# Transformer block with modulated norms, feed-forward layers, S5 and gated linear attention

A Trainium2 kernel in raw Bass, and a series of changes to it. Each change is traced through the code, then its result is given.

Each engine runs its own instruction stream, and counted semaphores order them. SyncE loads weight units into a ring of four slots, Pool splits each unit into a high and a low part, and TensorE forms each product with such a unit from three partial products in one of four PSUM slots of two banks. ScalarE and VectorE evacuate the slots, raise `slot_read`, and build the norms, the activations and their high and low parts `h_hi`, `h_lo`, `act_hi` and `act_lo`. Each feed-forward layer walks 22 tiles as five looped segments of four tiles and a tail of two; during the first layer VectorE also accumulates the modulation columns `mod`. The squares for the next norm are issued by ScalarE and summed by VectorE inside the tail segment.

## The inputs

The reference program's inputs, by name, type and shape:

~~~text
x: float32 [1, 512, 1024]
c: float32 [1, 1024]
ctx: float32 [1, 256, 1024]
c_ctx: float32 [1024]
ada_w: float32 [1, 1024, 9216]
ada_b: float32 [1, 9216]
ffn1_norm: float32 [1, 1024]
ffn1_w_gate: float32 [1, 1024, 2816]
ffn1_w_up: float32 [1, 1024, 2816]
ffn1_w_down: float32 [1, 2816, 1024]
mix_norm: float32 [1, 1024]
w_in: float32 [1, 1024, 4128]
s5_lambda_re: float32 [1, 2, 32, 64]
s5_lambda_im: float32 [1, 2, 32, 64]
s5_log_dt: float32 [1, 2, 32]
s5_b_re: float32 [1, 2, 32, 64, 16]
s5_b_im: float32 [1, 2, 32, 64, 16]
s5_c_re: float32 [1, 2, 32, 16, 64]
s5_c_im: float32 [1, 2, 32, 16, 64]
s5_d: float32 [1, 512]
s5_glu_w: float32 [1, 512, 512]
s5_glu_b: float32 [1, 512]
s5_out: float32 [1, 512, 1024]
gla_gate_up: float32 [1, 2, 16, 256]
gla_gate_b: float32 [1, 2, 256]
gla_norm: float32 [1, 512]
gla_out: float32 [1, 512, 1024]
w_o: float32 [1, 1024, 1024]
ffn2_norm: float32 [1, 1024]
ffn2_w_gate: float32 [1, 1024, 2816]
ffn2_w_up: float32 [1, 1024, 2816]
ffn2_w_down: float32 [1, 2816, 1024]
final_norm: float32 [1024]
~~~

## The kernel

This version passes the check below. Parts that the changes do not touch are left out, as marked.

~~~python
from contextlib import ExitStack
import math
import numpy as np
import concourse.bass as bass
from concourse import mybir
F32 = mybir.dt.float32
F32R = mybir.dt.float32r
I32 = mybir.dt.int32
ALU = mybir.AluOpType
ACT = mybir.ActivationFunctionType
AX = mybir.AxisListType
P = 128
D = 1024
KD = D // P
FF = 2816
NL, NC = 512, 256
NT = NL + NC
EPS = 1e-6
G, GC, SP5 = 32, 16, 64
W5 = G * GC
NDIR = 2
DG = NDIR * G
CH = 8
NCH = NT // CH
LCH = NL // CH
HEADS, DK, DV = 4, 64, 128
KEY, VAL = HEADS * DK, HEADS * DV
RANK = 16
LC = 64
GRID_W = 64
ROWS = NL // GRID_W
C_U, C_Q, C_K, C_V, C_R, C_G = 0, 512, 768, 1024, 1536, 2048
C_GA, C_GB = 2080, 3104
SEG = 4
NSEG = FF // P // SEG
TAIL = FF // P - NSEG * SEG
SLOTS = 4
FFN_UNITS = NSEG * (2 * SEG + 4) + 2 * TAIL + 4
FFN_JOBS = NSEG * (2 * SEG + KD) + 2 * TAIL + KD
ADA_START = 3
ADA_RING = 4
JSEG = 2 * SEG + KD
USEG = 2 * SEG + 4
UNIT, JOB = {}, {}
def _number(table, parts):
    n = 0
    for name, count in parts:
        table[name] = n
        n += count
    table["end"] = n
# ... lines 51 to 56 left out
NADA = 9 * KD
# ... lines 58 to 71 left out
TWO_PI = 2 * math.pi
# ... lines 73 to 75 left out
ROUND = 12582912.0
PI_MAX = 3.1415925
def build(nc, a, out):
    b_scr = nc.dram_tensor("b_scr", [DG, P, P], F32).ap()
    c_scr = nc.dram_tensor("c_scr", [P, DG, 9, GC], F32).ap()
    k_scr = nc.dram_tensor("k_scr", [GC, G, 15, GC], F32).ap()
    x_scr = nc.dram_tensor("x_scr", [P, KD, NL], F32).ap()
    g_scr = nc.dram_tensor("g_scr", [P, 2 * KD, NL], F32).ap()
    base = (nc.sbuf_base + 63) // 64 * 64
    top = [base]
    def place(name, shape, dt, at=None):
        size = int(np.prod(shape[1:])) * 4
        off = top[0] if at is None else at
        t = nc.alloc_sbuf_tensor_at(name, shape, dt, offset=off)
        if at is None:
            top[0] += (size + 63) // 64 * 64
        assert off + size <= nc.sbuf_usable_end, (name, off + size)
        return t
    KB = 1024
# ... lines 95 to 130 left out
    def mix(name, shape, dt=F32):
        size = int(np.prod(shape[1:])) * 4
        t = place(name, shape, dt, at=m[0])
        m[0] += (size + 63) // 64 * 64
        return t
# ... lines 136 to 202 left out
    ps = nc.alloc_psum_tensor("ps", [P, 8, 512], F32)
    def lat(j):
        return ps[:, 2 * (j % 4), :]
    def ctx_(j):
        return ps[:, 2 * (j % 4) + 1, :]
    def both(j, n):
        return ps[:, 2 * (j % 4):2 * (j % 4) + 2, 0:n]
    def ada_cols(j, c0=0):
        return lat(j)[:, c0:c0 + 2 * KD].rearrange("p (t v) -> p t v", v=2)
    ADA_COL = 384
    class Seg:
        def __init__(self, jobs, tiles):
            self.jobs, self.down0 = jobs, 2 * tiles
        def gu(self, v):
            return self.jobs + v
        def down(self, k):
            return self.jobs + self.down0 + k
    with ExitStack() as es:
        def sem(name):
            return es.enter_context(nc.semaphore(name))
# ... lines 223 to 232 left out
        silu_c = sem("silu_c")
        cols_ok = sem("cols_ok")
        act_hi_ok = sem("act_hi_ok")
        act_lo_ok = sem("act_lo_ok")
        sq_ok = sem("sq_ok")
        ssq_ok = sem("ssq_ok")
# ... lines 239 to 241 left out
        h_hi_ok = sem("h_hi_ok")
        h_ok = sem("h_ok")
        dve_own = sem("dve_own")
        act_own = sem("act_own")
# ... lines 246 to 290 left out
        def wait_read(eng, j):
            if j >= 4:
                eng.wait_ge(slot_read[j % 4], j // 4)
        def was_read(eng, j):
            eng.wait_ge(slot_read[j % 4], j // 4 + 1)
        def is_done(eng, j):
            eng.wait_ge(job_done, j + 1)
        SHIFT, SCALE_, GATE = 0, 1, 2
        @block.sync
        def _(sp):
            def unit(n, src, view):
                s = n % 4 if isinstance(n, int) else None
                sp.wait_ge(w_split, n + 1)
                sp.dma_start(view, src).then_inc(w_here[s], 16)
            def raw(s, k, c):
                return w_raw[:, s, 0:k * c].rearrange("p (k c) -> p k c", k=k)
            def ada_tile(g, k):
                s = k % ADA_RING
                if not isinstance(g, int) or KD * g + k >= ADA_RING:
                    sp.wait_ge(acc_ok, g * 16 + (2 * (k - ADA_RING) + 2))
                sp.dma_start(ada_w[:, s, :], a["ada_w"][0][P * k:P * k + P, bass.ds(g * D, D)])\
                    .then_inc(ada_here[s], 16)
# ... lines 313 to 319 left out
            sp.wait_ge(k_out, 16)
            def ffn(first, pre, with_ada):
                wg, wu, wd = (a[f"{pre}_{w}"][0] for w in ("w_gate", "w_up", "w_down"))
                gu_src = [w.rearrange("(k p) c -> p k c", p=P) for w in (wg, wu)]
                wd_src = wd.rearrange("(k p) c -> p k c", p=P)
                def seg(i, tiles):
                    n = first + i * (2 * SEG + 4)
                    for v in range(2 * tiles):
                        s = (first + v) % 4
                        sp.wait_ge(w_split, n + v + 1)
                        sp.dma_start(raw(s, KD, P), gu_src[v % 2][:, :, bass.ds(i * (SEG * P) + (v // 2) * P, P)])\
                            .then_inc(w_here[s], 16)
                        if with_ada:
                            for k in range(KD * v // (2 * tiles), KD * (v + 1) // (2 * tiles)):
                                ada_tile(i + ADA_START, k)
                    for v in range(4):
                        s = (first + v) % 4
                        sp.wait_ge(w_split, n + 2 * tiles + v + 1)
                        sp.dma_start(raw(s, tiles, 256), wd_src[:, bass.ds(i * SEG, tiles), 256 * v:256 * v + 256])\
                            .then_inc(w_here[s], 16)
                with sp.Fori(0, NSEG) as i:
                    seg(i, SEG)
                seg(NSEG, TAIL)
            ffn(UNIT["ffn1"], "ffn1", True)
            w_in = a["w_in"][0].rearrange("(k p) c -> p k c", p=P)
            def wide(n, c0):
                for q in range(4):
                    unit(n + q, w_in[:, 2 * q:2 * q + 2, c0:c0 + 512], raw((n + q) % 4, 2, 512))
            def tall(n, count, c0, c=P):
                for q in range(count):
                    unit(n + q, w_in[:, :, c0 + q * P:c0 + q * P + c], raw((n + q) % 4, KD, c))
            sp.wait_ge(xn_ok, 2 * KD)
            sp.dma_start(x_scr, x[:, :, 0:NL]).then_inc(x_spilled, 16)
            wide(UNIT["u"], C_U)
            tall(UNIT["glr"], 1, C_G, 2 * RANK)
            tall(UNIT["k"], 2, C_K)
            tall(UNIT["q"], 2, C_Q)
            sp.wait_ge(h_ok, 2 * KD)
            for b in range(8):
                if b >= 3:
                    sp.wait_ge(st_used, b - 2)
                sp.dma_start(stream[:, b % 3, :].rearrange("p (g c) -> p g c", g=8),
                             b_scr[8 * b:8 * b + 8].rearrange("g p c -> p g c")).then_inc(st_here[b % 3], 16)
            tall(UNIT["v"], 4, C_V)
            tall(UNIT["r"], 4, C_R)
            tall(UNIT["ga"], 8, C_GA)
            tall(UNIT["gb"], 8, C_GB)
            is_done(sp, JOB["vt"] + 5)
            for b in range(8):
                if b >= 2:
                    sp.wait_ge(st_used, 8 + b - 1)
                g0 = 4 * b
                for s in range(CH):
                    sp.dma_start(stream2[GC * s:GC * s + GC, b % 2, 0, :, :].rearrange("p g (t c) -> p g t c", c=GC),
                                 k_scr[:, g0:g0 + 4, 7 - s:15 - s, :]).then_inc(st_here[b % 2], 16)
                sp.dma_start(stream2[:, b % 2, 1, :, :].rearrange("p g (t c) -> p g t c", c=GC),
# ... lines 376 to 396 left out
            for q in range(8):
# ... lines 398 to 401 left out
                unit(n, w_o[:, :, P * q:P * q + P], raw(n % 4, KD, P))
            ffn(UNIT["ffn2"], "ffn2", False)
            for t in range(4):
                sp.wait_ge(outc_ok, t + 1)
# ... lines 406 to 409 left out
        def _(pool):
            pool.sem_inc(w_split, 4)
            pool.memset(ident[:, :], 0.0).then_inc(pool_own, 1)
            pool.memset(ones[:, :], 1.0).then_inc(consts, 1)
            pool.memset(eps[:, :], EPS).then_inc(consts, 1)
            pool.memset(halfpi[:, :], math.pi / 2).then_inc(consts, 1)
            pool.wait_ge(pool_own, 1)
            pool.affine_select(out=ident[:, :], in_=ident[:, :], compare_op=ALU.not_equal, fill=1.0, base=0,
                               pattern=[[-1, P]], channel_multiplier=1).then_inc(consts, 1)
            def parts(s, cols, made):
                pool.tensor_scalar(w_hi[:, s, 0:cols], w_raw[:, s, 0:cols], 1.0, 1.0, ALU.mult, ALU.mult)\
                    .then_inc(hi_made, 1)
                pool.wait_ge(hi_made, made)
                pool.tensor_tensor(w_lo[:, s, 0:cols], w_raw[:, s, 0:cols], w_hi[:, s, 0:cols].bitcast(F32),
                                   ALU.subtract).then_inc(w_split, 1)
            def split(n, cols):
                pool.wait_ge(w_here[n % 4], 16 * (n // 4 + 1))
                is_done(pool, last_user(n - 4))
                parts(n % 4, cols, n + 1)
            def ffn(units, jobs):
                with pool.Fori(0, NSEG) as i:
                    for v in range(USEG):
                        n = units + v
                        user = jobs + (v - 4 if v >= 4 and v - 4 < 2 * SEG else 2 * SEG + 2 * v + 1 - JSEG)
                        pool.wait_ge(w_here[n % 4], i * (4 * USEG) + 16 * (n // 4 + 1))
                        pool.wait_ge(job_done, i * JSEG + (user + 1))
                        pool.sem_inc(slot_taken, 1)
                        parts(n % 4, 1024, i * USEG + (n + 1))
                for v in range(2 * TAIL + 4):
                    n = units + NSEG * USEG + v
                    pool.wait_ge(w_here[n % 4], 16 * (n // 4 + 1))
                    is_done(pool, jobs + NSEG * JSEG + (v - 4 if v >= 4 else 2 * v + 1 - KD))
                    parts(n % 4, 1024 if v < 2 * TAIL else TAIL * 256, n + 1)
            pool.wait_ge(k_out, 16)
            ffn(UNIT["ffn1"], JOB["ffn1"])
            n = UNIT["u"]
            while n < UNIT["ffn2"]:
                split(n, 8 * 2 * RANK if n == UNIT["glr"] else 1024)
                if n == UNIT["u"] + 3:
                    pool.wait_ge(h_ok, 2 * KD)
                    pool.memset(zmask[:, :], 1.0).then_inc(pool_own, 1)
                    pool.memset(tri[:, :, :], 1.0).then_inc(pool_own, 1)
                    pool.memset(gate_up[:, :, :], 0.0).then_inc(gla_c, 1)
                    pool.wait_ge(pool_own, 3)
                    pool.memset(zmask[:, 0:NT:LC], 0.0).then_inc(masks_ok, 1)
                    pool.affine_select(out=tri[:, 0, :], in_=tri[:, 0, :], compare_op=ALU.is_ge, fill=0.0, base=0,
                                       pattern=[[1, P]], channel_multiplier=-1).then_inc(masks_ok, 1)
                    pool.affine_select(out=tri[:, 1, :], in_=tri[:, 1, :], compare_op=ALU.is_ge, fill=0.0, base=0,
                                       pattern=[[-1, P]], channel_multiplier=1).then_inc(masks_ok, 1)
                n += 1
            is_done(pool, JOB["wo"] + 5)
            ffn(UNIT["ffn2"], JOB["ffn2"])
        @block.tensor
        def _(pe):
            def split_mm(terms, k_wait=None):
                last = None
                for i, (sh, sl, moving) in enumerate(terms):
                    if k_wait is not None:
                        pe.wait_ge(h_ok, k_wait + i + 1)
                    for q, (st, part) in enumerate(((sl, 0), (sh, 1), (sh, 0))):
                        for mv in moving:
                            last = pe.matmul(mv[2], st, mv[part], start=(i == 0 and q == 0),
                                             stop=(i == len(terms) - 1 and q == 2))
                return last
            def wv(s, k, c):
                return [w[:, s, 0:k * c].rearrange("p (k c) -> p k c", k=k) for w in (w_hi, w_lo)]
            def transpose(o, i):
                return pe.transpose(o, i, ident[0:i.shape[0], 0:i.shape[0]])
            pe.wait_ge(consts, 8)
            pe.wait_ge(small_in, 16 * 20)
            transpose(lat(JOB["vec"])[:, 0:P], vecs[:, :]).then_inc(job_done, 1)
            j = JOB["lam"]
            pe.wait_ge(small_in, 16 * 20)
            transpose(lat(j)[:, 0:DG], lam_in[:, 0, :])
            transpose(lat(j)[:, P:P + 4], gn_in[:, :])
            transpose(lat(j)[:, DG:2 * DG], lam_in[:, 1, :]).then_inc(job_done, 1)
            pe.wait_ge(small_in, 16 * 20)
            for h in range(2):
                j = JOB["ct"] + h
                for t in range(4):
                    last = transpose(lat(j)[:, P * t:P * t + P], c_in[:, 4 * h + t, :, :].rearrange("p r s -> p (r s)"))
                last.then_inc(job_done, 1)
            pe.wait_ge(x_landed, 16 * 6)
            for k in range(KD):
# ... lines 494 to 499 left out
            for b in range(8):
# ... lines 501 to 511 left out
                for g in range(8):
                    o = (lat if g < 4 else ctx_)(j)[0:GC, P * (g % 4):P * (g % 4) + P]
                    last = pe.matmul(o, bb[:, 8 * b + g, :],
                                     cp[:, b % 2, g, lag0:lag0 + 8, :].rearrange("p s c -> p (s c)"),
                                     start=True, stop=True)
                last.then_inc(job_done, 1)
            def ada_sums(cols):
                for t in range(KD):
                    for v in range(2):
                        last = pe.matmul(cols[:, t, v:v + 1], ada_acc[:, v, P * t:P * t + P], ones[:, 0:1],
                                         start=True, stop=True)
                return last
            for g in range(ADA_START):
# ... lines 525 to 528 left out
            def norm_sum(j, n):
                nb = 1 if n == NL else 2
                pe.wait_ge(ssq_ok, norm_count[0] * KD + KD)
                norm_count[0] += 1
                wait_read(pe, j)
                for q in range(nb):
                    c = slice(512 * q, min(512 * q + 512, n))
                    last = pe.matmul((lat, ctx_)[q](j)[:, 0:c.stop - c.start], ones[:, :], ssq[:, c],
                                     start=True, stop=True)
                last.then_inc(job_done, 1)
            norm_count = [0]
            def ffn(units, jobs, n, norms, act_base):
                two = n == NT
                def seg(i, tiles):
                    un = units + i * USEG
                    js = Seg(jobs, tiles)
                    def slot_free(j):
                        pe.wait_ge(slot_read[j % 4], j // 4 + i * (JSEG // 4))
                    for v in range(2 * tiles):
                        s, j = (units + v) % 4, js.gu(v)
                        pe.wait_ge(w_split, un + (v + 5))
                        slot_free(j)
                        if two and v == 2 * tiles - 1:
                            pe.wait_ge(acc_ok, i * 16 + 16 * (ADA_START + 1))
                            ada_sums(ada_cols(j, ADA_COL))
                        wh, wl = wv(s, KD, P)
                        terms = []
                        for k in range(KD):
                            if two:
                                mv = [(h_hi[:, k, 384 * q:384 * q + 384], h_lo[:, k, 384 * q:384 * q + 384],
                                       (lat, ctx_)[q](j)[:, 0:384]) for q in range(2)]
                            else:
                                mv = [(h_hi[:, k, 0:NL], h_lo[:, k, 0:NL], lat(j))]
                            terms.append((wh[:, k, :], wl[:, k, :], mv))
                        split_mm(terms, KD * norms if v == 0 else None).then_inc(job_done, 1)
                    for v in range(4):
                        s = (units + 2 * tiles + v) % 4
                        pe.wait_ge(w_split, un + (2 * tiles + v + 5))
                        if v == 0:
                            pe.wait_ge(act_lo_ok, act_base + tiles + i * SEG)
                        wh, wl = wv(s, tiles, 256)
                        for q in range(2):
                            j = js.down(2 * v + q)
                            slot_free(j)
                            terms = []
                            for k in range(tiles):
                                mv = [(act_hi[:, k, 0:NL], act_lo[:, k, 0:NL], lat(j))]
                                if two:
                                    mv.append((act_hi[:, k, NL:NT], act_lo[:, k, NL:NT], ctx_(j)[:, 0:NC]))
                                terms.append((wh[:, k, P * q:P * q + P], wl[:, k, P * q:P * q + P], mv))
                            split_mm(terms).then_inc(job_done, 1)
                with pe.Fori(0, NSEG) as i:
                    seg(i, SEG)
                seg(NSEG, TAIL)
            norm_sum(JOB["norm0"], NT)
            ffn(UNIT["ffn1"], JOB["ffn1"], NT, 0, 0)
            norm_sum(JOB["norm1"], NT)
            def hview(t, k, cols):
                return t[:, k, :][:, cols]
            def wide_jobs(n, j0, count, cols, rows):
                for t in range(count):
                    j = j0 + t
                    if t == 0:
                        pe.wait_ge(w_split, n + 8)
                    wait_read(pe, j)
                    terms = []
                    for k in range(KD):
                        s = (n + k // 2) % 4
                        mv = [(w_hi[:, s, 512 * (k % 2):512 * (k % 2) + 512], w_lo[:, s, 512 * (k % 2):512 * (k % 2) + 512],
                               lat(j)[0:rows, :])]
                        terms.append((cols(h_hi, k, t), cols(h_lo, k, t), mv))
                    split_mm(terms, KD if t == 0 else None).then_inc(job_done, 1)
            def tall_jobs(n, j0, count, toks, c=P):
                for t in range(count):
                    j = j0 + t
                    pe.wait_ge(w_split, n + t + 5)
                    wait_read(pe, j)
                    wh, wl = wv((n + t) % 4, KD, c)
                    terms = []
                    for k in range(KD):
                        mv = [(h_hi[:, k, 0:NL], h_lo[:, k, 0:NL], lat(j)[0:c, :])]
                        if toks == NT:
                            mv.append((h_hi[:, k, NL:NT], h_lo[:, k, NL:NT], ctx_(j)[0:c, 0:NC]))
                        terms.append((wh[:, k, :], wl[:, k, :], mv))
                    split_mm(terms).then_inc(job_done, 1)
            wide_jobs(UNIT["u"], JOB["u"], CH, lambda h, k, t: h[:, k, t:NT:CH], NCH)
            tall_jobs(UNIT["glr"], JOB["glr"], 1, NT, 2 * RANK)
            tall_jobs(UNIT["k"], JOB["k"], 2, NT)
            tall_jobs(UNIT["q"], JOB["q"], 2, NL)
            for b in range(8):
                j = JOB["ut"] + b
                if b == 0:
                    for s in range(CH - 4, CH):
# ... lines 622 to 627 left out
            for b in range(16):
# ... lines 629 to 635 left out
                for q in range(4):
                    g = (4 * b + q) % G
                    e = (4 * b + q) % 8
                    last = pe.matmul(lat(j)[:, NCH * q:NCH * q + NCH], stream[:, b // 2 % 3, P * e:P * e + P],
                                     ut[:, g, :], start=True, stop=True)
                last.then_inc(job_done, 1)
                if b % 2:
# ... lines 643 to 658 left out
            for b in range(8):
# ... lines 660 to 662 left out
                for q in range(4):
                    g = 4 * b + q
                    o = lat(j)[0:LCH, P * q:P * q + P]
                    c0 = NC // CH
                    pe.matmul(o, ut[:, g, 0:LCH], stream2[:, b % 2, 0, q, :], start=True, stop=False)
                    pe.matmul(o, xs[:, c0 - 1:c0 - 1 + LCH, g], stream2[:, b % 2, 1, q, :], start=False, stop=False)
                    last = pe.matmul(o, hb[:, :, g], stream2[:, b % 2, 2, q, :],
                                     start=False, stop=True)
                last.then_inc(job_done, 1)
                is_done(pe, j)
# ... lines 673 to 683 left out
            for q in range(2):
# ... lines 685 to 687 left out
                for h in range(2):
                    j = JOB["glu"] + 2 * q + h
                    wait_read(pe, j)
                    split_mm([(wh[:, k, P * h:P * h + P], wl[:, k, P * h:P * h + P],
                               [(y_hi[:, k, :], y_lo[:, k, :], lat(j))]) for k in range(4)]).then_inc(job_done, 1)
            pe.wait_ge(small_in, 16 * 22)
            j = JOB["gla"]
            for ti in range(2):
                for d in range(2):
                    p_ = 2 * ti + d
                    wait_read(pe, j)
                    for q in range(2):
                        last = pe.matmul((lat, ctx_)[q](j)[:, 0:384], gate_up[:, d, P * ti:P * ti + P],
                                         glr[:, 384 * q:384 * q + 384], start=True, stop=True)
                    last.then_inc(job_done, 1)
                    j += 1
# ... lines 704 to 711 left out
                    for hp in range(2):
                        wait_read(pe, j)
                        for t in range(4):
                            last = pe.matmul(lat(j)[:, P * t:P * t + P], kz[:, hp, P * t:P * t + P],
                                             e1q[:, P * t:P * t + P], start=True, stop=True)
                        last.then_inc(job_done, 1)
                        j += 1
# ... lines 719 to 734 left out
                for t in range(4):
                    wait_read(pe, j)
                    for hp in range(2):
# ... lines 738 to 742 left out
                        for par in range(2):
                            for d in range(2):
                                last = pe.matmul(lat(j)[64 * par:64 * par + 64, c],
                                                 qz[:, d, hp, P * t + 64 * par:P * t + 64 * par + 64],
                                                 s_st[:, d, 2 * t + par, :], start=False,
                                                 stop=(par == 1 and d == 1), skip_group_check=True)
                    last.then_inc(job_done, 1)
                    j += 1
# ... lines 751 to 759 left out
            for q in range(8):
# ... lines 761 to 764 left out
                for h in range(2):
                    j = JOB["merge"] + 2 * q + h
                    wait_read(pe, j)
                    split_mm([(wh[:, k, P * h:P * h + P], wl[:, k, P * h:P * h + P],
                               [(yh[:, k, :], yl[:, k, :], lat(j))]) for k in range(4)]).then_inc(job_done, 1)
            pe.wait_ge(m_ok, KD)
            for q in range(KD):
# ... lines 772 to 774 left out
                wh, wl = wv(n % 4, KD, P)
                split_mm([(wh[:, k, :], wl[:, k, :], [(m_hi[:, k, :], m_lo[:, k, :], lat(j))])
                          for k in range(KD)]).then_inc(job_done, 1)
            norm_sum(JOB["norm2"], NL)
# ... lines 779 to 789 left out
        def _(act):
            own = [0]
            def link(ins):
                own[0] += 1
                ins.then_inc(act_own, 1)
                act.wait_ge(act_own, own[0])
# ... lines 796 to 798 left out
            for name, n in rows:
                src = a[name]
                while len(src.shape) > 1:
                    src = src.rearrange("a b -> (a b)") if len(src.shape) == 2 else src.rearrange("a b c -> (a b c)")
                act.dma_start(vecs[r0:r0 + n, :], src.rearrange("(r p) -> r p", p=P)).then_inc(small_in, 16)
                r0 += n
            for q, name in enumerate(("s5_lambda_re", "s5_lambda_im")):
                for h in range(2):
                    act.dma_start(lam_in[:, q, SP5 * h:SP5 * h + SP5], a[name][0].rearrange("d g p -> (d g) p"))\
                        .then_inc(small_in, 16)
            act.dma_start(s5t[:, 0, :], a["s5_log_dt"][0].rearrange("d g -> (d g)").partition_broadcast(P))\
                .then_inc(small_in, 16)
            for q, name in enumerate(("s5_c_re", "s5_c_im")):
                act.dma_start(c_in[:, :, q, :], a[name][0].rearrange("d g c p -> (d g c) p")
                              .rearrange("(t r) p -> r t p", r=P)).then_inc(small_in, 16)
            for q, name in enumerate(("s5_b_re", "s5_b_im")):
                act.dma_start(bm[64 * q:64 * q + 64, :, :], a[name][0].rearrange("d g p c -> p (d g) c"))\
                    .then_inc(small_in, 16)
            act.dma_start(gn_in[:, :], a["gla_norm"][0].rearrange("(r p) -> r p", p=P)).then_inc(small_in, 16)
            act.dma_start(dg5[:, :], a["s5_d"][0].rearrange("(g c) -> c g", c=GC),
                          allow_slow_non_contiguous=True).then_inc(small_in, 16)
            j = JOB["vec"]
            is_done(act, j)
            act.activation(vt[:, :], lat(j)[:, 0:P], ACT.Copy).then_inc(slot_read[j % 4], 1)
            was_read(act, j)
            for v, row in enumerate((104, 112)):
                ins = act.activation(cs[:, :, v], vt[:, row:row + 8], ACT.Silu)
            ins.then_inc(silu_c, 1)
# ... lines 827 to 856 left out
            act.dma_start(k_scr, kf[:, :, :, :]).then_inc(k_out, 16)
            act.wait_ge(b_out, 128)
            for s in range(2):
                act.wait_ge(c_out[s], 64)
            act.wait_ge(k_out, 16)
            def norm(q, j, n):
                for k in range(KD):
                    if q == 0:
                        was_read(act, JOB["x"] + k)
                    else:
                        was_read(act, (JOB["ffn1"] + FFN_JOBS - KD, JOB["wo"], JOB["ffn2"] + FFN_JOBS - KD)[q - 1] + k)
                    if k >= 2 or q:
                        act.wait_ge(ssq_ok, KD * q + k - 1)
                    act.activation(silu[:, k % 2, 0:n], x[:, k, 0:n], ACT.Square).then_inc(sq_ok, 1)
                is_done(act, j)
                ins = act.activation(rstd[:, 0:NL], lat(j), ACT.Sqrt, bias=eps[:, :], scale=1.0 / D)
                if n == NT:
                    ins = act.activation(rstd[:, NL:NT], ctx_(j)[:, 0:NC], ACT.Sqrt, bias=eps[:, :], scale=1.0 / D)
                ins.then_inc(slot_read[j % 4], 1)
                if q == 3:
                    return
                act.wait_ge(cols_ok, q + 1)
                for k in range(KD):
                    act.wait_ge(xn_ok, KD * q + k + 1)
                    parts = [(slice(0, NL), 0)] + ([(slice(NL, NT), 1)] if n == NT else [])
                    for c, v in parts:
                        ins = act.activation(h_hi[:, k, c], gu[:, k % 2, c], ACT.Identity,
                                             bias=mod[:, 24 * q + k, v:v + 1])
                    ins.then_inc(h_hi_ok, 1)
            def ffn(jobs, n):
                def seg(i, tiles):
                    js = Seg(jobs, tiles)
                    for f in range(tiles):
                        jg, ju = js.gu(2 * f), js.gu(2 * f + 1)
                        dst, src = silu[:, f % 2, 0:n], lat(jg)
                        if n == NT:
                            dst, src = dst.rearrange("p (b c) -> p b c", b=2), both(jg, 384)
                        act.wait_ge(job_done, (jg + 1) + i * JSEG)
                        act.activation(dst, src, ACT.Silu).then_inc(slot_read[jg % 4], 1)
                        act.wait_ge(slot_read[ju % 4], (ju // 4 + 1) + i * (JSEG // 4))
                        act.activation(act_hi[:, f, 0:n], gu[:, f % 2, 0:n], ACT.Copy).then_inc(act_hi_ok, 1)
                with act.Fori(0, NSEG) as i:
                    seg(i, SEG)
                seg(NSEG, TAIL)
            norm(0, JOB["norm0"], NT)
            ffn(JOB["ffn1"], NT)
            norm(1, JOB["norm1"], NT)
            act.wait_ge(h_ok, 2 * KD)
            for s in range(CH):
                j = JOB["u"] + s
                is_done(act, j)
                act.activation(u_tok[:, :, s, :], lat(j)[0:NCH, :].rearrange("p (g c) -> p g c", c=GC), ACT.Copy)\
                    .then_inc(slot_read[j % 4], 1)
            act.wait_ge(gla_c, 1)
            for d in range(2):
                act.dma_start(gate_up[RANK * d:RANK * d + RANK, d, :], a["gla_gate_up"][0, d]).then_inc(small_in, 16)
            def w_major(t):
                return t.rearrange("p (w r) -> p r w", r=ROWS)
            def row_major(t):
                return t.rearrange("p (r w) -> p r w", w=GRID_W)
            def evac_tokens(j, dst, n, rows, scale=1.0):
                is_done(act, j)
                ins = act.activation(w_major(dst[:, 0:NL]), row_major(lat(j)[0:rows, :]), ACT.Copy, scale=scale)
                if n == NT:
                    ins = act.activation(dst[:, NL:NT], ctx_(j)[0:rows, 0:NC], ACT.Copy)
                ins.then_inc(slot_read[j % 4], 1)
            evac_tokens(JOB["glr"], glr[:, :], NT, 2 * RANK)
            for q in range(2):
                evac_tokens(JOB["k"] + q, kt[:, q, :], NT, P)
# ... lines 926 to 968 left out
            def token_order(t):
                return t.rearrange("p (k t) -> p t k", t=CH)
# ... lines 971 to 1048 left out
        def _(dve):
            own = [0]
            def link(ins):
                own[0] += 1
                ins.then_inc(dve_own, 1)
                dve.wait_ge(dve_own, own[0])
            TT, TS, STT = dve.tensor_tensor, dve.tensor_scalar, dve.scalar_tensor_tensor
# ... lines 1056 to 1064 left out
            dve.tensor_copy(gn[:, :], lat(j)[:, P:P + 4])
            TS(lr, lat(j)[:, 0:DG], -1e-4, None, ALU.min).then_inc(slot_read[j % 4], 1)
            was_read(dve, j)
            dve.wait_ge(s5_act, 1)
# ... lines 1069 to 1111 left out
            def over_c(t, n=GC):
                return t.unsqueeze(2).to_broadcast([P, DG, n])
# ... lines 1114 to 1127 left out
                def power(t, n, rev):
                    w = t[:, 0:n, gs]
                    if rev:
                        w = w[:, ::-1, :]
                    return w.rearrange("p s g -> p g s").unsqueeze(3).to_broadcast([P, 8, n, GC])
                def matrix(t, n):
                    return t[:, gs, :].unsqueeze(2).to_broadcast([P, 8, n, GC])
# ... lines 1135 to 1166 left out
            def ada_add(g, k):
                s = k % ADA_RING
                dve.wait_ge(ada_here[s], g * (16 * KD // ADA_RING) + 16 * (k // ADA_RING + 1))
                for v in range(2):
                    if k == 0:
                        TS(ada_acc[:, v, :], ada_w[:, s, :], cs[:, k, v:v + 1], None, ALU.mult).then_inc(acc_ok, 1)
                    else:
                        dve.wait_ge(acc_ok, g * 16 + (2 * k + v - 1))
                        STT(ada_acc[:, v, :], ada_w[:, s, :], cs[:, k, v:v + 1], ada_acc[:, v, :],
                            ALU.mult, ALU.add).then_inc(acc_ok, 1)
            def ada_bias(cols, t):
                return TT(mod[:, t, :], cols, vt[:, t].unsqueeze(2).to_broadcast([P, KD, 2]), ALU.add)
            def scale_cols(q, g_row):
                STT(amul[:, q, :, :], mod[:, 24 * q + 8:24 * q + 16, :], 1.0,
                    vt[:, g_row:g_row + 8].unsqueeze(2).to_broadcast([P, 8, 2]), ALU.add, ALU.mult).then_inc(cols_ok, 1)
            dve.wait_ge(silu_c, 1)
            for g in range(ADA_START):
# ... lines 1184 to 1195 left out
            def add_square(q, k, n):
                dve.wait_ge(sq_ok, KD * q + k + 1)
                if k == 0:
                    dve.tensor_copy(ssq[:, 0:n], silu[:, 0, 0:n]).then_inc(ssq_ok, 1)
                else:
                    dve.wait_ge(ssq_ok, KD * q + k)
                    TT(ssq[:, 0:n], ssq[:, 0:n], silu[:, k % 2, 0:n], ALU.add).then_inc(ssq_ok, 1)
            def norm(q, j, n):
                was_read(dve, j)
                link(dve.reciprocal(rstd[:, 0:n], rstd[:, 0:n]))
                if q == 3:
                    for k in range(KD):
                        STT(x[:, k, 0:n], x[:, k, 0:n], vt[:, 96 + k:97 + k], rstd[:, 0:n], ALU.mult, ALU.mult)\
                            .then_inc(fin_ok, 1)
                    return
                parts = [(slice(0, NL), 0)] + ([(slice(NL, NT), 1)] if n == NT else [])
                def xn(k):
                    if k >= 2:
                        dve.wait_ge(h_ok, KD * q + k - 1)
                    for c, v in parts:
                        ins = STT(gu[:, k % 2, c], x[:, k, c], amul[:, q, k, v:v + 1], rstd[:, c], ALU.mult, ALU.mult)
                    ins.then_inc(xn_ok, 1)
                xn(0)
                for k in range(KD):
                    if k + 1 < KD:
                        xn(k + 1)
                    dve.wait_ge(xn_ok, KD * q + k + 1)
                    dve.wait_ge(h_hi_ok, KD * q + k + 1)
                    for c, v in parts:
                        ins = STT(h_lo[:, k, c], gu[:, k % 2, c], mod[:, 24 * q + k, v:v + 1],
                                  h_hi[:, k, c].bitcast(F32), ALU.add, ALU.subtract)
                    ins.then_inc(h_ok, 1)
            def ffn(jobs, n, q, act_base):
                def seg(i, tiles):
                    js = Seg(jobs, tiles)
                    def done(j):
                        dve.wait_ge(job_done, (j + 1) + i * JSEG)
                    def read(j):
                        dve.wait_ge(slot_read[j % 4], (j // 4 + 1) + i * (JSEG // 4))
                    ada = ((0, 3), (3, 6), (6, 8), (8, 8)) if tiles == SEG else ((0, 5), (5, 8))
                    for f_ in range(tiles):
                        jg, ju = js.gu(2 * f_), js.gu(2 * f_ + 1)
                        if q == 0:
                            for k in range(*ada[f_]):
                                ada_add(i + ADA_START, k)
                        read(jg)
                        done(ju)
                        if n == NT:
                            dst, sl = (t[:, f_ % 2, :].rearrange("p (b c) -> p b c", b=2) for t in (gu, silu))
                            src = both(ju, 384)
                        else:
                            dst, src, sl = gu[:, f_ % 2, 0:n], lat(ju), silu[:, f_ % 2, 0:n]
                        if q == 0 and f_ == tiles - 1:
                            ada_bias(ada_cols(ju, ADA_COL), bass.ds(i * KD + KD * ADA_START, KD))
                        STT(dst, src, 0.5, sl, ALU.mult, ALU.mult).then_inc(slot_read[ju % 4], 1)
                        read(ju)
                        dve.wait_ge(act_hi_ok, (act_base + f_ + 1) + i * SEG)
                        TT(act_lo[:, f_, 0:n], gu[:, f_ % 2, 0:n], act_hi[:, f_, 0:n].bitcast(F32), ALU.subtract)\
                            .then_inc(act_lo_ok, 1)
                    for k in range(KD):
                        j = js.down(k)
                        done(j)
                        g = 24 * q + 16 + k
                        ins = STT(x[:, k, 0:NL], lat(j), mod[:, g, 0:1], x[:, k, 0:NL], ALU.mult, ALU.add)
                        if n == NT:
                            ins = STT(x[:, k, NL:NT], ctx_(j)[:, 0:NC], mod[:, g, 1:2], x[:, k, NL:NT],
                                      ALU.mult, ALU.add)
                        ins.then_inc(slot_read[j % 4], 1)
                        if tiles == TAIL and k:
                            add_square(q + 1, k - 1, n)
                    if tiles == TAIL:
                        add_square(q + 1, KD - 1, n)
                    read(js.down(KD - 1))
                with dve.Fori(0, NSEG) as i:
                    seg(i, SEG)
                seg(NSEG, TAIL)
# ... lines 1272 to 1278 left out
            for q in range(4):
                was_read(dve, JOB["xs"] + 12 + q)
            def step(jj, count, first=False):
                prev, cur = xs[:, jj - 1, :], xs[:, jj, :]
                if isinstance(jj, int) is False:
# ... lines 1284 to 1439 left out
_INS = ['x', 'c', 'ctx', 'c_ctx', 'ada_w', 'ada_b', 'ffn1_norm', 'ffn1_w_gate', 'ffn1_w_up', 'ffn1_w_down', 'mix_norm',
# ... lines 1441 to 1443 left out
def kernel(**inputs):
# ... lines 1445 to 1450 left out
    for name in _INS:
        v = _np.ascontiguousarray(inputs[name])
        arrays[f"in_{name}_dram"] = v
        args[name] = nc.dram_tensor(f"in_{name}_dram", v.shape, _mybir.dt.from_np(v.dtype), kind="ExternalInput").ap()
    out = nc.dram_tensor("out_0_dram", (1, NL, D), _mybir.dt.float32, kind="ExternalOutput").ap()
# ... lines 1456 to 1459 left out
~~~

## The check

Each version is built for the chip and then run in the instruction-level simulator with its race detector on. The run must end, and the outputs must be finite and agree with the reference within bounds. A version can fail by a data race (a PSUM bank conflict among them), a semaphore race, a deadlock, NaN or inf, wrong values, a read of memory that it has not written, or a refusal by the build. The simulator fills memory that was never written with NaN and refuses most reads of bytes that still belong to an earlier tile.

## Change 1, to the kernel above

~~~diff
--- before.py
+++ after.py
@@ -875,7 +875,6 @@
                 ins.then_inc(slot_read[j % 4], 1)
                 if q == 3:
                     return
-                act.wait_ge(cols_ok, q + 1)
                 for k in range(KD):
                     act.wait_ge(xn_ok, KD * q + k + 1)
                     parts = [(slice(0, NL), 0)] + ([(slice(NL, NT), 1)] if n == NT else [])
~~~

The change deletes ScalarE's wait on `cols_ok` in `norm`, so the `h_hi` activations follow only the `xn_ok` wait before reading `gu` and `mod`. Two things are to be checked: whether `xn_ok` alone orders VectorE's writes of the `mod` columns before the bias reads for every `q`, and whether VectorE's own `xn` reads `amul` only after `scale_cols` has completed.

For norm `q` ScalarE takes its bias from `mod[:, 24 * q + k, v:v + 1]`: columns 0-7, 24-31 and 48-55. VectorE writes them through `ada_bias`. Columns 0-23 are the three groups of `for g in range(ADA_START):`, and the first `ffn` writes `bass.ds(i * KD + KD * ADA_START, KD)`, so 24-31 at `i = 0` and 48-55 at `i = 3`. These writes precede the matching `norm` on VectorE's queue, which the Trainium skill (PSUM — Partial Sum Buffer) calls strict FIFO. `xn_ok` rises with the `STT` in `xn`, issued only after `link(dve.reciprocal(rstd[:, 0:n], rstd[:, 0:n]))` has finished. A count of `KD * q + k + 1` therefore lies behind the bias columns.

`scale_cols` fills `amul[:, q, :, :]` on VectorE, and `xn` reads it on VectorE. Between them stands the reciprocal, whose `dve_own` increment is awaited. The Trainium skill (VectorE: DVE Perf Modes) states that a semaphore or one intervening operation removes a stale same-engine read. Both are present, so `xn` reads finished scales.

Verdict: it passes the check.

Result: the version passed the check.

## Change 2, on top of change 1

~~~diff
--- before.py
+++ after.py
@@ -348,10 +348,10 @@
             def tall(n, count, c0, c=P):
                 for q in range(count):
                     unit(n + q, w_in[:, :, c0 + q * P:c0 + q * P + c], raw((n + q) % 4, KD, c))
+            wide(UNIT["u"], C_U)
+            tall(UNIT["glr"], 1, C_G, 2 * RANK)
             sp.wait_ge(xn_ok, 2 * KD)
             sp.dma_start(x_scr, x[:, :, 0:NL]).then_inc(x_spilled, 16)
-            wide(UNIT["u"], C_U)
-            tall(UNIT["glr"], 1, C_G, 2 * RANK)
             tall(UNIT["k"], 2, C_K)
             tall(UNIT["q"], 2, C_Q)
             sp.wait_ge(h_ok, 2 * KD)
@@ -461,15 +461,19 @@
             ffn(UNIT["ffn2"], JOB["ffn2"])
         @block.tensor
         def _(pe):
-            def split_mm(terms, k_wait=None):
+            def split_mm(terms):
                 last = None
-                for i, (sh, sl, moving) in enumerate(terms):
-                    if k_wait is not None:
-                        pe.wait_ge(h_ok, k_wait + i + 1)
+                first = True
+                for n, term in enumerate(terms):
+                    if len(term) == 2:
+                        pe.wait_ge(*term)
+                        continue
+                    sh, sl, moving = term
                     for q, (st, part) in enumerate(((sl, 0), (sh, 1), (sh, 0))):
                         for mv in moving:
-                            last = pe.matmul(mv[2], st, mv[part], start=(i == 0 and q == 0),
-                                             stop=(i == len(terms) - 1 and q == 2))
+                            last = pe.matmul(mv[2], st, mv[part], start=(first and q == 0),
+                                             stop=(n == len(terms) - 1 and q == 2))
+                    first = False
                 return last
             def wv(s, k, c):
                 return [w[:, s, 0:k * c].rearrange("p (k c) -> p k c", k=k) for w in (w_hi, w_lo)]
@@ -554,24 +558,26 @@
                         wh, wl = wv(s, KD, P)
                         terms = []
                         for k in range(KD):
+                            if v == 0:
+                                terms.append((h_ok, KD * norms + k + 1))
                             if two:
                                 mv = [(h_hi[:, k, 384 * q:384 * q + 384], h_lo[:, k, 384 * q:384 * q + 384],
                                        (lat, ctx_)[q](j)[:, 0:384]) for q in range(2)]
                             else:
                                 mv = [(h_hi[:, k, 0:NL], h_lo[:, k, 0:NL], lat(j))]
                             terms.append((wh[:, k, :], wl[:, k, :], mv))
-                        split_mm(terms, KD * norms if v == 0 else None).then_inc(job_done, 1)
+                        split_mm(terms).then_inc(job_done, 1)
                     for v in range(4):
                         s = (units + 2 * tiles + v) % 4
                         pe.wait_ge(w_split, un + (2 * tiles + v + 5))
-                        if v == 0:
-                            pe.wait_ge(act_lo_ok, act_base + tiles + i * SEG)
                         wh, wl = wv(s, tiles, 256)
                         for q in range(2):
                             j = js.down(2 * v + q)
                             slot_free(j)
                             terms = []
                             for k in range(tiles):
+                                if v == 0 and q == 0:
+                                    terms.append((act_lo_ok, act_base + k + 1 + i * SEG))
                                 mv = [(act_hi[:, k, 0:NL], act_lo[:, k, 0:NL], lat(j))]
                                 if two:
                                     mv.append((act_hi[:, k, NL:NT], act_lo[:, k, NL:NT], ctx_(j)[:, 0:NC]))
@@ -594,10 +600,12 @@
                     terms = []
                     for k in range(KD):
                         s = (n + k // 2) % 4
+                        if t == 0:
+                            terms.append((h_ok, KD + k + 1))
                         mv = [(w_hi[:, s, 512 * (k % 2):512 * (k % 2) + 512], w_lo[:, s, 512 * (k % 2):512 * (k % 2) + 512],
                                lat(j)[0:rows, :])]
                         terms.append((cols(h_hi, k, t), cols(h_lo, k, t), mv))
-                    split_mm(terms, KD if t == 0 else None).then_inc(job_done, 1)
+                    split_mm(terms).then_inc(job_done, 1)
             def tall_jobs(n, j0, count, toks, c=P):
                 for t in range(count):
                     j = j0 + t
@@ -897,8 +905,10 @@
                 with act.Fori(0, NSEG) as i:
                     seg(i, SEG)
                 seg(NSEG, TAIL)
+            act.wait_ge(cols_ok, 1)
             norm(0, JOB["norm0"], NT)
             ffn(JOB["ffn1"], NT)
+            act.wait_ge(cols_ok, 2)
             norm(1, JOB["norm1"], NT)
             act.wait_ge(h_ok, 2 * KD)
             for s in range(CH):
~~~

The change issues the `u` and `glr` loads before the `x_scr` spill, passes waits to `split_mm` as terms with `act_lo_ok` awaited per tile, and puts ScalarE `cols_ok` waits before two norms. Two things are to be checked: whether each `act_lo_ok` threshold covers the tile its matmuls read, and whether `cols_ok` reaches 2 without squares that ScalarE issues after that wait.

VectorE's `TT(act_lo[:, f_, 0:n], ...)` raises `act_lo_ok` once per tile, in tile order, after waiting for `act_hi_ok` at `(act_base + f_ + 1) + i * SEG`. The count `act_base + k + 1 + i * SEG` thus means that tile `k` of both buffers is written. Only the job with `v == 0 and q == 0` carries these waits; the other seven down jobs follow it in TensorE's stream. Each threshold covers its tile.

`cols_ok` at 2 is the `scale_cols` of `q = 1`. It reads `mod` columns 32-39, written at `i = 1` of VectorE's first `ffn`, so it comes once that `ffn` has passed its tail. In the tail, after the evacuation of `js.down(1)`, `add_square(1, 0, n)` needs `sq_ok` at 9, while `norm(0, ...)` has given 8. ScalarE issues the ninth `ACT.Square` inside `norm(1, ...)`, behind `act.wait_ge(cols_ok, 2)`.

ScalarE waits for VectorE and VectorE for ScalarE. With `js.down(2)` unread, TensorE's `slot_free` for `js.down(6)`, which shares its slot, never passes.

Verdict: it deadlocks.

Result: the version deadlocked.

~~~text
DeadlockException: Deadlock detected!
simulate(): machine quiescent with 51 timeline(s) still parked — deadlock:
  core 0 I-2660: parked on DeviceAcquire { device: Engine { engine: PE, component: WAIT_STAGE }, role: OTHER, parts: DeviceParts { mask: 65535, mode: 0 } }
  core 0 I-2660: parked on SemWait { wait: SyncWait { sync_type: semaphore, id: 103, ant_name: Some("slot_read2"), wait_mode: sem_ge_imm, wait_value: Some(30), wait_reg: None }, receive_overhead_ns: 29 }
  core 0 I-2661: parked on DeviceAcquire { device: Engine { engine: PE, component: WAIT_STAGE }, role: OTHER, parts: DeviceParts { mask: 65535, mode: 0 } }
  core 0 I-2662: parked on DeviceAcquire { device: Engine { engine: PE, component: WAIT_STAGE }, role: OTHER, parts: DeviceParts { mask: 65535, mode: 0 } }
[cut]
~~~

## Change 3, on top of change 1

~~~diff
--- before.py
+++ after.py
@@ -348,10 +348,10 @@
             def tall(n, count, c0, c=P):
                 for q in range(count):
                     unit(n + q, w_in[:, :, c0 + q * P:c0 + q * P + c], raw((n + q) % 4, KD, c))
+            wide(UNIT["u"], C_U)
+            tall(UNIT["glr"], 1, C_G, 2 * RANK)
             sp.wait_ge(xn_ok, 2 * KD)
             sp.dma_start(x_scr, x[:, :, 0:NL]).then_inc(x_spilled, 16)
-            wide(UNIT["u"], C_U)
-            tall(UNIT["glr"], 1, C_G, 2 * RANK)
             tall(UNIT["k"], 2, C_K)
             tall(UNIT["q"], 2, C_Q)
             sp.wait_ge(h_ok, 2 * KD)
@@ -897,8 +897,10 @@
                 with act.Fori(0, NSEG) as i:
                     seg(i, SEG)
                 seg(NSEG, TAIL)
+            act.wait_ge(cols_ok, 1)
             norm(0, JOB["norm0"], NT)
             ffn(JOB["ffn1"], NT)
+            act.wait_ge(cols_ok, 2)
             norm(1, JOB["norm1"], NT)
             act.wait_ge(h_ok, 2 * KD)
             for s in range(CH):
~~~

The change issues the `u` and `glr` weight loads before the `xn_ok` wait and `x_scr` spill, and adds ScalarE waits on `cols_ok` before the first two norms. Two things are to be checked: whether the `w_split` counts those loads await are reachable before `x_spilled` rises, and whether `cols_ok` reaches 2 without any `sq_ok` increment from `norm(1, ...)`.

Pool starts `w_split` at 4 and every `parts` adds 1, so `sp.wait_ge(w_split, n + 1)` asks that unit `n - 4` has been split. For the four `u` units these are the last four units of the first `ffn`; for `glr` it is the first `u` unit. Pool splits them behind `w_here` and `job_done`, which the loads and TensorE's tail jobs supply. The spill's `x_spilled` enters none of these waits, so the reordered loads wait on nothing that comes after them.

`cols_ok` reaches 2 at the `scale_cols` of `q = 1`, which reads `mod` columns 32-39 from `i = 1` of VectorE's first `ffn` and so follows that `ffn`. Its tail evacuates `js.down(0)` and `js.down(1)`, then `add_square(1, 0, n)` waits for `sq_ok` at 9. Eight squares come from `norm(0, ...)`. The ninth belongs to `norm(1, ...)`, which ScalarE enters only past `act.wait_ge(cols_ok, 2)`.

Neither engine can move. `js.down(2)` stays unread, and TensorE halts in `slot_free` for `js.down(6)`, the next job in that slot.

Verdict: it deadlocks.

Result: the version deadlocked.

~~~text
DeadlockException: Deadlock detected!
simulate(): machine quiescent with 51 timeline(s) still parked — deadlock:
  core 0 I-2650: parked on DeviceAcquire { device: Engine { engine: PE, component: WAIT_STAGE }, role: OTHER, parts: DeviceParts { mask: 65535, mode: 0 } }
  core 0 I-2650: parked on SemWait { wait: SyncWait { sync_type: semaphore, id: 103, ant_name: Some("slot_read2"), wait_mode: sem_ge_imm, wait_value: Some(30), wait_reg: None }, receive_overhead_ns: 29 }
  core 0 I-2651: parked on DeviceAcquire { device: Engine { engine: PE, component: WAIT_STAGE }, role: OTHER, parts: DeviceParts { mask: 65535, mode: 0 } }
  core 0 I-2652: parked on DeviceAcquire { device: Engine { engine: PE, component: WAIT_STAGE }, role: OTHER, parts: DeviceParts { mask: 65535, mode: 0 } }
[cut]
~~~

## Change 4, to the kernel above

~~~diff
--- before.py
+++ after.py
@@ -461,15 +461,19 @@
             ffn(UNIT["ffn2"], JOB["ffn2"])
         @block.tensor
         def _(pe):
-            def split_mm(terms, k_wait=None):
+            def split_mm(terms):
                 last = None
-                for i, (sh, sl, moving) in enumerate(terms):
-                    if k_wait is not None:
-                        pe.wait_ge(h_ok, k_wait + i + 1)
+                first = True
+                for n, term in enumerate(terms):
+                    if len(term) == 2:
+                        pe.wait_ge(*term)
+                        continue
+                    sh, sl, moving = term
                     for q, (st, part) in enumerate(((sl, 0), (sh, 1), (sh, 0))):
                         for mv in moving:
-                            last = pe.matmul(mv[2], st, mv[part], start=(i == 0 and q == 0),
-                                             stop=(i == len(terms) - 1 and q == 2))
+                            last = pe.matmul(mv[2], st, mv[part], start=(first and q == 0),
+                                             stop=(n == len(terms) - 1 and q == 2))
+                    first = False
                 return last
             def wv(s, k, c):
                 return [w[:, s, 0:k * c].rearrange("p (k c) -> p k c", k=k) for w in (w_hi, w_lo)]
@@ -554,24 +558,26 @@
                         wh, wl = wv(s, KD, P)
                         terms = []
                         for k in range(KD):
+                            if v == 0:
+                                terms.append((h_ok, KD * norms + k + 1))
                             if two:
                                 mv = [(h_hi[:, k, 384 * q:384 * q + 384], h_lo[:, k, 384 * q:384 * q + 384],
                                        (lat, ctx_)[q](j)[:, 0:384]) for q in range(2)]
                             else:
                                 mv = [(h_hi[:, k, 0:NL], h_lo[:, k, 0:NL], lat(j))]
                             terms.append((wh[:, k, :], wl[:, k, :], mv))
-                        split_mm(terms, KD * norms if v == 0 else None).then_inc(job_done, 1)
+                        split_mm(terms).then_inc(job_done, 1)
                     for v in range(4):
                         s = (units + 2 * tiles + v) % 4
                         pe.wait_ge(w_split, un + (2 * tiles + v + 5))
-                        if v == 0:
-                            pe.wait_ge(act_lo_ok, act_base + tiles + i * SEG)
                         wh, wl = wv(s, tiles, 256)
                         for q in range(2):
                             j = js.down(2 * v + q)
                             slot_free(j)
                             terms = []
                             for k in range(tiles):
+                                if v == 0 and q == 0:
+                                    terms.append((act_lo_ok, act_base + k + 1 + i * SEG))
                                 mv = [(act_hi[:, k, 0:NL], act_lo[:, k, 0:NL], lat(j))]
                                 if two:
                                     mv.append((act_hi[:, k, NL:NT], act_lo[:, k, NL:NT], ctx_(j)[:, 0:NC]))
@@ -594,10 +600,12 @@
                     terms = []
                     for k in range(KD):
                         s = (n + k // 2) % 4
+                        if t == 0:
+                            terms.append((h_ok, KD + k + 1))
                         mv = [(w_hi[:, s, 512 * (k % 2):512 * (k % 2) + 512], w_lo[:, s, 512 * (k % 2):512 * (k % 2) + 512],
                                lat(j)[0:rows, :])]
                         terms.append((cols(h_hi, k, t), cols(h_lo, k, t), mv))
-                    split_mm(terms, KD if t == 0 else None).then_inc(job_done, 1)
+                    split_mm(terms).then_inc(job_done, 1)
             def tall_jobs(n, j0, count, toks, c=P):
                 for t in range(count):
                     j = j0 + t
~~~

The change lets `split_mm` take waits as two-element terms, keeps the `h_ok` waits in that form, and replaces the single `act_lo_ok` wait with one per tile. Two things are to be checked: whether `act_base + k + 1 + i * SEG` guarantees that tile `k` of `act_hi` and `act_lo` is written, and whether `start` and `stop` still mark exactly each group's first and last matmuls.

For each tile VectorE waits for `act_hi_ok` at `(act_base + f_ + 1) + i * SEG`, then its `TT` writes `act_lo[:, f_, 0:n]` and adds 1 to `act_lo_ok`. Tiles go in order, `SEG` per looped segment, so `act_base + k + 1 + i * SEG` is the increment of tile `k` itself, with `act_hi` behind it. Down job `v == 0`, `q == 0` passes all `tiles` waits, ending at the old single threshold, and TensorE issues the other seven down jobs after it. The gate and up jobs that VectorE needs stand ahead of these waits in TensorE's stream, so waiting inside the group blocks none of them.

In `split_mm` a wait takes `continue` before `first = False`, so `first` lasts until the first matmul term is done. `start` then falls on that term's `q == 0` matmul for each output. Every wait is appended before its matmul term. The gate list of `v == 0` has 16 entries and ends with the matmul of `k = 7`, where `stop` falls. The `h_ok` counts stay `KD * norms + k + 1` in `ffn` and `KD + k + 1` in `wide_jobs`.

Verdict: it passes the check.

Result: the version passed the check.

## Change 5, on top of change 4

~~~diff
--- before.py
+++ after.py
@@ -348,10 +348,10 @@
             def tall(n, count, c0, c=P):
                 for q in range(count):
                     unit(n + q, w_in[:, :, c0 + q * P:c0 + q * P + c], raw((n + q) % 4, KD, c))
+            wide(UNIT["u"], C_U)
+            tall(UNIT["glr"], 1, C_G, 2 * RANK)
             sp.wait_ge(xn_ok, 2 * KD)
             sp.dma_start(x_scr, x[:, :, 0:NL]).then_inc(x_spilled, 16)
-            wide(UNIT["u"], C_U)
-            tall(UNIT["glr"], 1, C_G, 2 * RANK)
             tall(UNIT["k"], 2, C_K)
             tall(UNIT["q"], 2, C_Q)
             sp.wait_ge(h_ok, 2 * KD)
@@ -883,7 +883,6 @@
                 ins.then_inc(slot_read[j % 4], 1)
                 if q == 3:
                     return
-                act.wait_ge(cols_ok, q + 1)
                 for k in range(KD):
                     act.wait_ge(xn_ok, KD * q + k + 1)
                     parts = [(slice(0, NL), 0)] + ([(slice(NL, NT), 1)] if n == NT else [])
@@ -894,6 +893,7 @@
             def ffn(jobs, n):
                 def seg(i, tiles):
                     js = Seg(jobs, tiles)
+                    jseg = JSEG
                     for f in range(tiles):
                         jg, ju = js.gu(2 * f), js.gu(2 * f + 1)
                         dst, src = silu[:, f % 2, 0:n], lat(jg)
~~~

The change issues the `u` and `glr` loads before the `x_scr` spill, deletes ScalarE's `cols_ok` wait in `norm`, and adds an unused local `jseg`. Two things are to be checked: whether the `w_split` counts those loads await are reachable before `x_spilled` rises, and whether `xn_ok` alone orders VectorE's writes of `mod` before the `h_hi` activations read it as bias.

`pool.sem_inc(w_split, 4)` starts the count at 4 and each `parts` adds 1, so a load of unit `n` asks for the split of unit `n - 4`. The four `u` loads need the last four units of the first `ffn` split, and the `glr` load needs the first `u` unit split. Pool does that behind `w_here` and `job_done` of TensorE's tail jobs. Those jobs come before the sum of the second norm, hence before `xn_ok` can reach `2 * KD`. No load waits for the spill that now follows it.

`xn_ok` rises with VectorE's `STT` in `xn`. The bias columns `mod[:, 24 * q + k, v:v + 1]` come from `ada_bias` on VectorE: 0-7 from the `ADA_START` groups, 24-31 and 48-55 at `i = 0` and `i = 3` of the first `ffn`. Before `xn`, VectorE awaits its reciprocal through `link`. The Trainium skill (VectorE: DVE Perf Modes) counts a semaphore or one intervening operation as enough for VectorE's own reads, which covers `amul`. The `mod` writes are earlier still, so ScalarE reads finished columns.

Verdict: it passes the check.

Result: the version passed the check.

## Change 6, to the kernel above

~~~diff
--- before.py
+++ after.py
@@ -560,7 +560,7 @@
                             else:
                                 mv = [(h_hi[:, k, 0:NL], h_lo[:, k, 0:NL], lat(j))]
                             terms.append((wh[:, k, :], wl[:, k, :], mv))
-                        split_mm(terms, KD * norms if v == 0 else None).then_inc(job_done, 1)
+                        split_mm(terms).then_inc(job_done, 1)
                     for v in range(4):
                         s = (units + 2 * tiles + v) % 4
                         pe.wait_ge(w_split, un + (2 * tiles + v + 5))
~~~

The change drops the `k_wait` argument in TensorE's `ffn`, so its first gate matmuls no longer wait on `h_ok`, while `wide_jobs` still does. Two things are to be checked: whether the `w_split` and `slot_read` waits order the writes of `h_hi` and `h_lo` before the `v == 0` matmuls, and whether the later `v` jobs, reading the same buffers, are ordered after those writes too.

At `i == 0` and `v == 0` of the first `ffn`, TensorE passes `pe.wait_ge(w_split, un + (v + 5))` and `slot_free(j)`. Pool raises `w_split` behind `w_here` and the job `jobs + 2 * SEG + 1 - JSEG`, that is `jobs - 7`. `slot_free` needs job `jobs - 4` read. Both concern weight slots and PSUM slots, not `h_hi` or `h_lo`.

ScalarE writes `h_hi` by `ACT.Identity` after `is_done(act, j)` on the norm sum, its `ACT.Sqrt`, VectorE's reciprocal and `xn(0)`. TensorE has issued that sum in `norm_sum(JOB["norm0"], NT)` and waits for none of these steps. Its first matmul takes `(sl, 0)` at `k = 0` and moves `h_hi[:, 0, 0:384]` with nothing that holds it back until ScalarE's first write of `h_hi`.

The jobs `v` 1 to 3 are a second fault. They wait for their `w_split` counts and for reads of `jobs - 3` to `jobs - 1`, none of which covers `h_hi` or `h_lo`; the last `h_ok` wait ahead of them stood in the `v == 0` job. TensorE issues `v == 0` first, so its read of `h_hi` is the first to fail.

Verdict: it reads memory that it has not written, or goes out of bounds.

Result: the version read memory that it had not written, or went out of bounds.

~~~text
RuntimeError: Attempt to read data for sbuf tensor h_hi_52 (id: 9) accessed memory that's potentially conflicting with
  - x_in_134 (line 89, 
~~~
